# A change to a kernel

A Trainium2 kernel in Tile. Each change is traced through the code before it is run; then its result is given, and at the end why.

## The inputs

From the reference program:

~~~python
D_MODEL = 2048
BATCH = 1
SEQ = 256
DEPTH = 2
HEAD_DIM = 64
N_MIX_HEADS = D_MODEL // HEAD_DIM
A_HEADS = N_MIX_HEADS // 4
A_KV_HEADS = A_HEADS // 4
B_HEADS = N_MIX_HEADS // 4
C_HEADS = N_MIX_HEADS - A_HEADS - B_HEADS
C_KV_HEADS = C_HEADS // 4
A_W = A_HEADS * HEAD_DIM
A_KV_W = A_KV_HEADS * HEAD_DIM
B_W = B_HEADS * HEAD_DIM
C_W = C_HEADS * HEAD_DIM
C_KV_W = C_KV_HEADS * HEAD_DIM
MIX_WIDTH = A_W + B_W + C_W
IN_SIZES = [A_W, A_KV_W, A_KV_W, B_W, B_W, B_W, C_W, C_KV_W, C_KV_W]
IN_WIDTH = sum(IN_SIZES)
IN_SPLITS = [int(v) for v in np.cumsum(IN_SIZES)[:-1]]
WINDOW = 128
A_BLOCK = 128
T5_BUCKETS = 32
T5_MAX_DIST = 128
GRID_W = 64
NA_ROWS_MAX = 8
NA_COLS = 16
NA_QCOLS = 16
C_BLOCK = 128
ROPE_THETA = 10000.0
D_FF = 4 * D_MODEL
EPS = 1e-6
MASK_VALUE = -1e30
kernel_name = "hymba_style_hybrid_encoder"
_drawn_inputs = setup_inputs
def setup_inputs(seed: int = 0) -> dict:
    key = jax.random.key(seed)
    ks = jax.random.split(key, 16)
    f32 = jnp.float32
    def nrm(k, shape, scale):
        return jax.random.normal(k, shape, f32) * scale
    return {
        "x": nrm(ks[0], (BATCH, SEQ, D_MODEL), 1.0),
        "norm_mix": 1.0 + nrm(ks[1], (DEPTH, D_MODEL), 0.02),
        "w_in": nrm(ks[2], (DEPTH, D_MODEL, IN_WIDTH), D_MODEL ** -0.5),
        "a_sink": nrm(ks[3], (DEPTH, A_HEADS), 0.5),
        "t5_table": nrm(ks[4], (T5_BUCKETS, A_HEADS), 0.5),
        "b_rpb": nrm(ks[5], (DEPTH, B_HEADS, 2 * NA_ROWS_MAX - 1, 2 * NA_COLS - 1), 0.5),
        "c_q_gain": 1.0 + nrm(ks[6], (DEPTH, HEAD_DIM), 0.02),
        "c_k_gain": 1.0 + nrm(ks[7], (DEPTH, HEAD_DIM), 0.02),
        "out_gain_a": 1.0 + nrm(ks[8], (DEPTH, A_W), 0.02),
        "out_gain_b": 1.0 + nrm(ks[9], (DEPTH, B_W), 0.02),
        "out_gain_c": 1.0 + nrm(ks[10], (DEPTH, C_W), 0.02),
        "w_o": nrm(ks[11], (DEPTH, MIX_WIDTH, D_MODEL), MIX_WIDTH ** -0.5),
        "norm_mlp": 1.0 + nrm(ks[12], (DEPTH, D_MODEL), 0.02),
        "w_up": nrm(ks[13], (DEPTH, D_MODEL, D_FF), D_MODEL ** -0.5),
        "w_down": nrm(ks[14], (DEPTH, D_FF, D_MODEL), D_FF ** -0.5),
        "norm_final": 1.0 + nrm(ks[15], (D_MODEL,), 0.02),
    }
def setup_inputs(seed=0):
    import zlib
    import numpy as np
    out = dict(_drawn_inputs(seed))
    spreads = {}
    factors = {'a_sink': 8.0,
     'c_q_gain': 5.568,
     'c_k_gain': 5.201,
     'out_gain_a': 6.288,
     'out_gain_b': 6.2,
     'out_gain_c': 4.218,
     'norm_mlp': 3.061,
     'norm_final': 2.754}
    for name, (base, spread) in spreads.items():
        noise = np.random.default_rng([zlib.crc32(name.encode()), seed]).standard_normal(out[name].shape)
        drawn = base * np.exp(spread * noise) if base else spread * noise
        out[name] = __import__('jax').numpy.asarray(drawn.astype(out[name].dtype))
    for name, factor in factors.items():
        out[name] = (out[name] * factor).astype(out[name].dtype)
    return out
~~~

## The kernel

This version passes the check below. Parts that the changes do not touch are left out, as marked.

~~~python
from collections import deque
from contextlib import ExitStack, nullcontext
import numpy as np
import concourse.bass as bass
import concourse.tile as tile
from concourse import mybir
from concourse._compat import with_exitstack
from concourse.masks import make_identity
F32 = mybir.dt.float32
F32R = mybir.dt.float32r
AF = mybir.ActivationFunctionType
ALU = mybir.AluOpType
AX = mybir.AxisListType
P = 128
D = 2048
L = 2
NT = 2
DFF = 8192
EPS = 1e-6
NEG = -1e30
NKB = D // P
IN_CHUNKS = ("qa", "kva", "kvc", "qc0", "qc1", "vb", "b0", "b1")
OUT_ORDER = "ACB"
GROUP_BLOCKS = {"A": (0, 1), "B": (2, 3), "C": (4, 5, 6, 7)}
def f(ap):
    return ap.bitcast(F32)
@with_exitstack
def tile_trunk(ctx: ExitStack, tc: tile.TileContext, x_in, w_in, w_o, w_up, w_down,
               gains, rowp, t5, rpb, gfin, cst, onehot, out):
    nc = tc.nc
    LOOK_LOAD, LOOK_SPLIT, LOOK_PREP, BUDGET = 7, 2, 5, 2.2
    N_WARM = 6
    D_X, D_S, D_SS, D_T, D_PV, D_QK, D_RQ, D_RK, D_SQ, D_R = 6.0, 6.0, 7.0, 18.0, 6.0, 6.0, 24.0, 16.0, 6.0, 4.0
    cp = ctx.enter_context(tc.tile_pool(name="cp", bufs=1))
    wp = ctx.enter_context(tc.tile_pool(name="wp", bufs=1))
    dp = ctx.enter_context(tc.tile_pool(name="dp", bufs=1))
    sp = ctx.enter_context(tc.tile_pool(name="sp", bufs=1))
    pp = ctx.enter_context(tc.tile_pool(name="pp", bufs=1, space=bass.MemoryType.PSUM))
    drp = ctx.enter_context(tc.tile_pool(name="drp", bufs=1, space=bass.MemoryType.DRAM))
    uid = [0]
    def nm(s):
        uid[0] += 1
        return f"{s}_{uid[0]}"
    def big(dt, *shape):
        return dp.tile([P, *shape], dt, tag="big", bufs=24, name=nm("big"))
    def mid(dt, *shape):
        return dp.tile([P, *shape], dt, tag="mid", bufs=6, name=nm("mid"))
    def side(*shape):
        return sp.tile([P, 1024], F32, tag="side", bufs=4, name=nm("side"))
    def spare(dt, h):
        return wp.tile([P, 2, 512], dt, tag=f"spare{h}", bufs=1, name=nm("spare"))
    def small(n):
        return sp.tile([P, n], F32, tag="small", bufs=24, name=nm("sm"))
    def mm_bank():
        return pp.tile([P, 512], F32, tag="bank", bufs=6, name=nm("mm"))
    def tr_bank():
        return pp.tile([P, 512], F32, tag="bank", bufs=6, name=nm("tr"))
    def score_banks():
        return pp.tile([P, 4, 256], F32, tag="S", bufs=1, name=nm("S"))
    ident = cp.tile([P, P], F32, name="ident")
    make_identity(nc, ident)
    gn = cp.tile([P, L, 3, NKB], F32, name="gn")
    x = cp.tile([P, NT, D], F32, name="x")
    cs = cp.tile([P, 320], F32, name="cs")
# ... lines 65 to 67 left out
    rp = cp.tile([P, L, 136], F32, name="rp")
    full = cp.tile([P, P], F32, name="full")
    nc.vector.memset(full, 1.0)
    rrow = cp.tile([P, 256], F32, name="rrow")
    mhalf = cp.tile([P, 16], F32, name="mhalf")
    nc.vector.memset(mhalf, -0.5)
    zero1 = cp.tile([P, 1], F32, name="zero1")
    nc.vector.memset(zero1, 0.0)
    negsink = cp.tile([P, L, 8], F32, name="negsink")
    avec = drp.tile([8, 512], F32, name="avec")
    ctab, stab = {}, {}
    def load_x(c0, c1):
        nc.sync.dma_start(x[:, :, c0:c1], x_in[:, c0:c1].rearrange("(t p) d -> p t d", p=P))
    def setup_loads():
        nc.sync.dma_start(cs, cst)
        nc.sync.dma_start(rp, rowp.rearrange("p (l k) -> p l k", l=L))
    def setup_tables():
        nc.vector.tensor_scalar(negsink, rp[:, :, 0:8], -1.0, None, op0=ALU.mult)
        for l in range(L):
            nc.vector.tensor_scalar(rp[:, l, 8:72], rp[:, l, 8:72], 0.125, None, op0=ALU.mult)
            for which, off in (("q", 8), ("k", 72)):
                g = rp[:, l:l + 1, off:off + 64]
                c = cp.tile([P, NT, 64], F32, name=f"ctab_{which}{l}")
                s = cp.tile([P, NT, 64], F32, name=f"stab_{which}{l}")
# ... lines 92 to 97 left out
    def setup_avec():
        t5x = cp.tile([33, 8], F32, name="t5x")
        nc.vector.memset(t5x[32:33, :], NEG)
        nc.sync.dma_start(t5x[0:32, :], t5)
        oh = dp.tile([33, 512], F32, tag="mid", bufs=6, name="oh")
        nc.sync.dma_start(oh, onehot)
        avs = dp.tile([8, 512], F32, tag="mid", bufs=6, name="avs")
        def mm():
            avp = tr_bank()
            nc.tensor.matmul(avp[0:8, :], t5x, oh, start=True, stop=True)
            nc.vector.tensor_copy(avs, avp[0:8, :])
            nc.sync.dma_start(avec, avs)
        add(mm, cost=0.9, delay=15.0)
# ... lines 111 to 115 left out
    def pinned():
        es = ExitStack()
        if hook[0]:
            for ins in (last_pe[0], last_act[0]):
                if ins is not None:
                    es.enter_context(tc.issue_after(ins))
        return es
    class Piece:
        pass
    def add(fn, cost, after=(), delay=0, front=False):
        p = Piece()
        p.fn, p.cost, p.after, p.delay, p.at, p.done = fn, cost, after, delay, cur[0], None
        bgq.insert(0 if front else len(bgq), p)
        return p
    def emit(p):
        bgq.remove(p)
        cur[0] += p.cost
        p.done = cur[0]
        p.fn()
    def tick():
        cur[0] += 2.6
        spent = 0.0
        for p in list(bgq):
            if spent and spent + p.cost > BUDGET:
                break
            if any(q.done is None for q in p.after):
                continue
            t0 = max([q.done + d for q, d in zip(p.after, p.delay)]) if p.after else p.at + p.delay
            if t0 <= cur[0]:
                emit(p)
                spent += p.cost
    def need(flag):
        while flag not in flags:
            emit(bgq[0])
    def halves(rows):
        return rows.rearrange("p k (s c) -> p s k c", s=2)
    def hprep(key, gcol, j, hT, ss, done, fin_rs, queue=True):
        def sq(t):
            junk = mid(F32, 512)
            last_sq[0] = nc.scalar.activation(junk, x[:, t, j * 512:(j + 1) * 512], AF.Square, bias=zero1[:, 0:1],
                                              accum_out=ss[:, t * 4 + j:t * 4 + j + 1]).ins
            if (j, t) == (3, 1):
                fin_rs()
        def half(h):
            ps = tr_bank()
            psv = ps.rearrange("p (k t c) -> p k t c", k=2, t=NT)
# ... lines 162 to 177 left out
        def p(h):
            half(h)
            flags.add((done, 2 * j + h))
        def p1():
            p(1)
            sq(0)
            sq(1)
# ... lines 185 to 187 left out
        add(p1, 0.45, after=(a,), delay=(0,))
    def mean_eps(ss, n_in, scale):
        tot = small(2)
        nc.vector.tensor_reduce(tot, ss.rearrange("p (t j) -> p t j", t=2), axis=AX.X, op=ALU.add)
        ms = small(2)
        nc.vector.tensor_scalar(ms, tot, scale, EPS, op0=ALU.mult, op1=ALU.add)
        return ms
    def rsqrt(ms, n):
        r = small(n)
        nc.gpsimd.tensor_tensor(r, ms, mhalf[:, 0:n], op=ALU.pow)
        return r
    def q_transposes(src, pr0, qT):
        ps = tr_bank()
        psv = ps.rearrange("p (k t c) -> p k t c", k=2, t=NT)
# ... lines 202 to 205 left out
        for par in range(2):
            lo, hi = 64 * par, 64 * par + 64
            nc.scalar.copy(qT[0:64, par::2, :], psr[lo:hi, :, :])
        for par in range(2):
            lo, hi = 64 * par, 64 * par + 64
            nc.vector.tensor_sub(qT[64:128, par::2, :], psr[lo:hi, :, :], f(qT[0:64, par::2, :]))
    def k_transposes(src, pr0, npr, kh, kl):
        ps = tr_bank()
        psv = ps.rearrange("p (k t c) -> p k t c", k=2, t=NT)
# ... lines 215 to 220 left out
        for rows, z, par in parts:
            nc.scalar.copy(kh[rows, par::2, :], z)
        for rows, z, par in parts:
            nc.vector.tensor_sub(kl[rows, par::2, :], z, f(kh[rows, par::2, :]))
    def v_split(ps, parts, t, r):
        src = [ps[:, c0:c0 + nh * 64].rearrange("p (h d) -> p h d", h=nh) for c0, nh, _ in parts]
        for s, (_, _, V) in zip(src, parts):
            nc.scalar.activation(V[:, t, :, 0, :], s, AF.Copy, scale=r)
        for s, (_, _, V) in zip(src, parts):
            nc.vector.scalar_tensor_tensor(V[:, t, :, 1, :], s, r, f(V[:, t, :, 0, :]),
                                           op0=ALU.mult, op1=ALU.subtract)
    def rope(raw, H, which, l, outs):
# ... lines 233 to 245 left out
        t2 = big(F32, NT, H, 64)
# ... lines 247 to 258 left out
        r = sp.tile([P, n], F32, tag="rq", bufs=3, name=nm("rq"))
# ... lines 260 to 264 left out
    def queue_unit(u, *preps):
        after = list(preps) + last_s[-1:]
        sc = add(lambda: unit_scores(u), 0.87, after=after, delay=[D_S] * len(preps) + [D_SS])
        tr = add(lambda: unit_transp(u), 0.87, after=(sc,), delay=(D_T,))
        add(lambda: unit_pv(u), 0.87, after=(tr,), delay=(D_PV,))
        last_s.append(sc)
    def unit_scores(u):
        S = score_banks()
# ... lines 273 to 310 left out
    def unit_transp(u):
        u.ph = big(F32R, 2, 512)
        u.pl = big(F32R, 2, 512)
        for kb in range(2):
            ps = tr_bank()
            for s in range(4):
                c = u.col(s)
                nc.tensor.transpose(ps[:, c * P:(c + 1) * P], u.p[:, s, kb * P:(kb + 1) * P], ident)
            nc.scalar.copy(u.ph[:, kb, :], ps)
            nc.vector.tensor_sub(u.pl[:, kb, :], ps, f(u.ph[:, kb, :]))
    def unit_pv(u):
# ... lines 322 to 337 left out
        ot = dp.tile([64, 512], F32, tag="mid", bufs=6, name=nm("ot"))
        nc.scalar.copy(ot, ps[64:128, :])
        raw = u.raw()
        for par in range(2):
# ... lines 342 to 351 left out
    def mix_prep(l, grp, blk, raw, mixT, sqacc, done):
        m = big(F32R, 2, 2, 256)
        mixT[blk] = m
        for kk in range(2):
# ... lines 356 to 362 left out
        if first:
            acc = sp.tile([P, 256], F32, tag="sqacc", bufs=3, name=nm("sqacc"))
# ... lines 365 to 370 left out
        if blk == GROUP_BLOCKS[grp][-1]:
            add(lambda: mix_rs(l, grp, acc, done), 0.45, delay=D_SQ)
            flags.add(("mix", l, grp))
    def mix_rs(l, grp, acc, done):
        ps = tr_bank()
        for t in range(NT):
            nc.tensor.matmul(ps[:, t * 64:(t + 1) * 64], acc[:, t * P:(t + 1) * P], full[:, 0:64], start=True, stop=True)
        ms = small(2)
        nc.vector.tensor_scalar(ms, ps[:, 0:128].rearrange("p (t c) -> p t c", t=2)[:, :, 0],
                                1.0 / (256 * len(GROUP_BLOCKS[grp])), EPS, op0=ALU.mult, op1=ALU.add)
        done["r" + grp] = rsqrt(ms, 2)
        flags.add(("mixr", l, grp))
    steps = []
    class Step:
        def __init__(self, src, kk, n, pre, mm, fourth=True, loads=None, prep=None, raw=None, post=None):
            self.src, self.kk, self.n, self.pre, self.mm, self.fourth = src, kk, n, pre, mm, fourth
            self.loads, self.prep, self.raw, self.post = loads or [], prep, raw, post
    def mode_b(banks, h_tile, wh, wl, sub, first, last, n=512, blocks=(0, 1), lo_last=False):
        def one(t, i, part):
            kk = sub[i]
            a = h_tile[i][:, int(part == "lh"), kk, t * P:(t + 1) * P]
            return nc.tensor.matmul(banks[t][:, 0:n], a, (wl if part == "hl" else wh)[:, i, :],
                                    start=first and i == 0 and part == "hh",
                                    stop=last and i == len(sub) - 1 and part == stop).ins
        if hook[0]:
            stop = "hl"
            for part in ("hh", "lh", "hl"):
                with pinned():
                    ins = [one(t, i, part) for t in blocks for i in range(len(sub))]
                last_pe[0] = ins[-1]
                if part == "hh":
                    hook[0]()
            return
        if lo_last:
            stop = "hl"
            for part in ("hh", "lh", "hl"):
                for t in blocks:
                    for i in range(len(sub)):
                        one(t, i, part)
            return
        stop = "lh"
        for t in blocks:
            for i in range(len(sub)):
                for part in ("hh", "hl", "lh"):
                    one(t, i, part)
    state = {}
    def layer_steps(l):
        st = {"hT": [None] * 8, "ss": small(8), "mixT": [None] * 8, "sqacc": {}, "rg": {}, "V": {}, "q": {}, "k": {}}
        state[l] = st
        def rs_mix():
            st["r"] = rsqrt(mean_eps(st["ss"], 4, 1.0 / D), 2)
        def mlp_rs():
            r = rsqrt(mean_eps(st["ss2"], 4, 1.0 / D), 2)
            def rows():
                dg = mid(F32, 2, P)
                for t in range(NT):
                    nc.vector.tensor_scalar(dg[:, t, :], ident, r[:, t:t + 1], None, op0=ALU.mult)
                ps = tr_bank()
                for t in range(NT):
                    nc.tensor.matmul(ps[:, t * P:(t + 1) * P], full, dg[:, t, :], start=True, stop=True)
                nc.vector.tensor_copy(rrow, ps[:, 0:256])
                flags.add(("rrow", l))
            add(rows, 0.45, delay=D_R, front=True)
        st["rs_mix"] = rs_mix
        def proj_evac(name, banks):
# ... lines 436 to 446 left out
            elif name == "vb":
                V = [big(F32R, NT, 4, 2, 64) for _ in range(2)]
# ... lines 449 to 451 left out
            elif name == "kvc":
                raw = mid(F32, NT, 4, 64)
                V = big(F32R, NT, 4, 2, 64)
# ... lines 455 to 460 left out
                def outs(t, a, b):
                    nc.gpsimd.tensor_add(ks[:, t, :].rearrange("p (h d) -> p h d", h=4), a, b)
# ... lines 463 to 466 left out
            elif name in ("qc0", "qc1"):
# ... lines 468 to 472 left out
                def outs(t, a, b):
                    nc.gpsimd.tensor_add(qs[:, t, :].rearrange("p (h d) -> p h d", h=8), a, b)
# ... lines 475 to 477 left out
                for g in range(2):
                    qT = big(F32R, 4, 256)
                    pq = add(lambda g=g, qT=qT: q_transposes(qs, 2 * g, qT), 0.45, delay=D_RQ)
                    for qb in range(2):
                        c0 = qb * 8 + 4 * g
                        queue_unit(g_unit(l, st, "C", 2 * i + g, qb, qT, kh, kl, st["V"]["C"],
                                          rq=rq[:, c0:c0 + 4]), pq, st["kC"])
            elif name == "qa":
                qs = big(F32, NT, 512)
                for t in range(NT):
                    nc.scalar.activation(qs[:, t, :], banks[t], AF.Copy, scale=r[:, t:t + 1])
                st["q"]["A"], st["qA"] = [], []
                for g in range(2):
                    qT = big(F32R, 4, 256)
                    st["q"]["A"].append(qT)
                    st["qA"].append(add(lambda g=g, qT=qT: q_transposes(qs, 2 * g, qT), 0.45, delay=D_QK))
            else:
                ks = mid(F32, NT, P)
                V = mid(F32R, NT, 2, 2, 64)
                for t in range(NT):
                    nc.scalar.activation(ks[:, t, :], banks[t][:, 0:P], AF.Copy, scale=r[:, t:t + 1])
                    v_split(banks[t], [(128, 2, V)], t, r[:, t:t + 1])
                kh, kl = mid(F32R, 2, 256), mid(F32R, 2, 256)
                pk = add(lambda: k_transposes(ks, 0, 1, kh, kl), 0.3, delay=D_QK)
                for g in range(2):
                    bias = bias_a(g)
# ... lines 504 to 506 left out
        for name in IN_CHUNKS:
            wide = name != "kva"
            nk = 2 if wide else 4
            nst = NKB // nk
            n = 512 if wide else 256
            box = {}
            for k in range(nst):
                src = w_in[l, ti]
                ti += 1
                def pre(k=k, nk=nk):
                    need((("mix", l), (k * nk + nk - 1) // 2))
                def mm(wh, wl, k=k, nk=nk, nst=nst, n=n, box=box, name=name):
                    if k == 0:
                        box["b"] = [mm_bank(), mm_bank()]
                    hts = [halves(st["hT"][(k * nk + i) // 2]) for i in range(nk)]
                    mode_b(box["b"], hts, wh, wl, [(k * nk + i) % 2 for i in range(nk)], k == 0, k == nst - 1, n)
                    if k == nst - 1:
                        proj_evac(name, box["b"])
                steps.append(Step(src, nk, n, pre, mm))
        st["hT2"], st["ss2"] = [None] * 8, small(8)
        i = 0
        for grp in OUT_ORDER:
            blks = GROUP_BLOCKS[grp]
            for j in range(4):
                box = {}
                for bi, blk in enumerate(blks):
                    src = w_o[l, i]
                    i += 1
                    def pre(grp=grp):
                        need(("mix", l, grp))
                    def mm(wh, wl, grp=grp, j=j, bi=bi, blk=blk, nb=len(blks), box=box):
                        if bi == 0:
                            box["b"] = [mm_bank(), mm_bank()]
                        mode_b(box["b"], [st["mixT"][blk]] * 2, wh, wl, [0, 1], bi == 0, bi == nb - 1)
                        if bi == nb - 1:
                            need(("mixr", l, grp))
                            r = st["rg"]["r" + grp]
                            for t in range(NT):
                                xs = x[:, t, j * 512:(j + 1) * 512]
                                nc.vector.scalar_tensor_tensor(xs, box["b"][t], r[:, t:t + 1], xs,
                                                               op0=ALU.mult, op1=ALU.add)
                            if grp == OUT_ORDER[-1]:
                                hprep(l, 2, j, st["hT2"], st["ss2"], ("mlp", l), mlp_rs)
                    steps.append(Step(src, 2, 512, pre, mm))
        uT, sT = {}, {}
        def up_steps(g):
            out_, evacs = [], []
            for q in range(4 * g, 4 * g + 4):
                box = {}
                def evac(q=q, box=box):
                    need(("rrow", l))
                    a = mid(F32, 2, 256)
                    for i in range(2):
                        nc.scalar.copy(a[:, i, :], box["b"][i][:, 256:512])
                        nc.vector.tensor_add(a[:, i, :], a[:, i, :], box["b"][i][:, 0:256])
                    nc.vector.scalar_tensor_tensor(
                        a, a, 0.0, rrow.rearrange("p (o c) -> p o c", o=1).to_broadcast([P, 2, 256]),
                        op0=ALU.max, op1=ALU.mult)
                    nc.scalar.activation(a, a, AF.Square, bias=zero1[:, 0:1])
                    u = big(F32R, 2, 2, 256)
                    nc.scalar.copy(u[:, 0], a)
                    nc.vector.tensor_sub(u[:, 1], a, f(u[:, 0]))
                    uT[q] = u
                    if q < 28:
                        sums_of(q, a)
                for s in range(4):
                    def pre(s=s):
                        need((("mlp", l), 2 * s + 1))
                    def mm(wh, wl, s=s, q=q, box=box, evac=evac):
                        if s == 0:
                            box["b"] = [mm_bank(), mm_bank()]
                        for kk in range(4):
                            ht = st["hT2"][2 * s + kk // 2][:, kk % 2, :]
                            for fs in range(2):
                                nc.tensor.matmul(box["b"][fs], wh[:, kk, fs * P:(fs + 1) * P], ht,
                                                 start=s == 0 and kk == 0, stop=False, skip_group_check=True)
                        for kk in range(4):
                            ht = st["hT2"][2 * s + kk // 2][:, kk % 2, :]
                            for fs in range(2):
                                nc.tensor.matmul(box["b"][fs][:, 0:256], wl[:, kk, fs * P:(fs + 1) * P], ht[:, 0:256],
                                                 start=False, stop=s == 3 and kk == 3, skip_group_check=True)
                        if s == 3 and q > 0:
                            evac()
                    out_.append(Step(w_up[l, q * 4 + s], 4, 256, pre, mm, fourth=False,
                                     post=evacs[0] if (q, s) == (1, 0) else None))
                    if s == 0:
                        evacs.append(evac)
            return out_
        def sums_of(q, a):
            v = a.rearrange("p k (t c) -> p (k t) c", t=2)
            sm = mid(F32, 4, P)
            a11, a21, a12 = v[:, 0, :], v[:, 1, :], v[:, 2, :]
            nc.vector.tensor_sub(sm[:, 0:2, :], v[:, 0:4:3, :], v[:, 1:2, :].to_broadcast([P, 2, P]))
            nc.vector.scalar_tensor_tensor(sm[:, 2, :], sm[:, 1, :], -1.0, a11, op0=ALU.mult, op1=ALU.subtract)
            nc.vector.scalar_tensor_tensor(sm[:, 3, :], sm[:, 2, :], -1.0, a12, op0=ALU.mult, op1=ALU.subtract)
            t = big(F32R, 2, 4, P)
            nc.scalar.copy(t[:, 0], sm)
            nc.vector.tensor_sub(t[:, 1], sm, f(t[:, 0]))
            sT[q] = t
        def down_steps(g, js):
            out_ = []
            for j in js:
                box = {}
                for k in range(4):
                    def mm(wh, wl, j=j, k=k, box=box):
                        if k == 0:
                            box["b"] = [mm_bank(), mm_bank()]
                            box["w"] = []
                        final = l == L - 1 and g == 7 and j == 3
                        hts = [uT[4 * g + k]] * 2
                        mode_b(box["b"], hts, wh, wl, [0, 1], k == 0, k == 3, blocks=(0,) if final else (0, 1),
                               lo_last=g < 7)
                        box["w"].append((hts, wh, wl))
                        if k < 3:
                            return
                        def evac(t):
                            xs = x[:, t, j * 512:(j + 1) * 512]
                            nc.vector.tensor_add(xs, xs, box["b"][t])
                        if final:
                            evac(0)
                            final_block(0)
                            tail = [mm_bank(), mm_bank()]
                            for c in range(2):
                                cols = slice(c * 256, c * 256 + 256)
                                for i, (hts, vh, vl) in enumerate(box["w"]):
                                    mode_b([None, tail[c]], hts, vh[:, :, cols], vl[:, :, cols], [0, 1],
                                           i == 0, i == 3, n=256, blocks=(1,))
                                xs = x[:, 1, 1536 + c * 256:1792 + c * 256]
                                nc.vector.tensor_add(xs, xs, tail[c][:, 0:256])
                                square_cols(1, 1536 + c * 256, 256, fin["ss"][:, 7 + c:8 + c])
                            final_block(1)
                            return
                        evac(0)
                        evac(1)
                        if g == 7:
                            layer_end(l, j)
                    out_.append(Step(w_down[l, (g * 4 + j) * 4 + k], 2, 512, None, mm, fourth=g == 7))
            return out_
        def strassen_steps(g):
            raw, t2, box = {}, {}, {}
            def src(par, j, h):
                return w_down[l, g * 16 + (par * 2 + j) * 2 + h]
            def left(name, q):
                if name[0] == "A":
                    t, kk = int(name[1]) - 1, int(name[2]) - 1
                    return [uT[q][:, i, kk, t * P:(t + 1) * P] for i in range(2)]
                return [sT[q][:, i, "3124".index(name[1]), :] for i in range(2)]
            def evac(bank, t, j, sign):
                xs = x[:, t, j * 512:(j + 1) * 512]
                op = nc.vector.tensor_add if sign > 0 else nc.vector.tensor_sub
                op(xs, xs, bank)
            plan = [("P1", "A11", "a", True, (0, 0, 1)), ("P6", "S2", "a", False, (1, 0, 1)),
                    ("P7", "S3", "d", True, (1, 1, -1)), ("P5", "S1", "a", False, (1, 1, -1)),
                    ("P3", "S4", "a", False, (0, 1, -1)), ("P2", "A12", "b", True, (0, 0, 1)),
                    ("P4", "A22", "d", False, (1, 0, 1))]
            out_ = []
            for name, lf, bk, fresh, dst in plan:
                for h in range(2):
                    def mm(wh, wl, name=name, lf=lf, bk=bk, fresh=fresh, dst=dst, h=h):
                        if (name, h) == ("P1", 0):
                            pair = score_banks().rearrange("p (b i) n -> p b (i n)", i=2)
                            box["a"], box["d"] = pair[:, 0], pair[:, 1]
                        if (name, h) == ("P2", 0):
                            box["b"] = mm_bank()
                        o = box[bk]
                        ops = [left(lf, 2 * h + i + 4 * g) for i in range(2)]
                        for a, w in ((0, wh), (1, wh), (0, wl)):
                            for i in range(2):
                                nc.tensor.matmul(o, ops[i][a], w[:, i, :], skip_group_check=True,
                                                 start=fresh and h == 0 and i == 0 and a == 0 and w is wh,
                                                 stop=h == 1 and i == 1 and w is wl)
                        if h == 1:
                            evac(o, *dst)
                    loads, prep, get = [], None, None
                    if name == "P1":
                        loads = [(("B11", h), src(0, 0, h), lambda h=h: spare(F32, h))]
                        get = lambda h=h: raw["B11", h]
                    elif name == "P6":
                        loads = [(("B12", h), src(0, 1, h), None), (("B22", h), src(1, 1, h), None)]
                        def prep(h=h):
                            nc.vector.tensor_add(raw["B11", h], raw["B11", h], raw["B12", h])
                            t2[h] = big(F32, 2, 512)
                            nc.vector.tensor_add(t2[h], raw["B22", h], raw["B11", h])
                        get = lambda h=h: t2[h]
                    elif name == "P7":
                        def prep(h=h):
                            nc.vector.tensor_add(raw["B12", h], raw["B12", h], raw["B22", h])
                        get = lambda h=h: raw["B12", h]
                    elif name == "P5":
                        get = lambda h=h: raw["B11", h]
                    elif name == "P3":
                        get = lambda h=h: raw["B22", h]
                    elif name == "P2":
                        loads = [(("B21", h), src(1, 0, h), None)]
                        get = lambda h=h: raw["B21", h]
                    else:
                        def prep(h=h):
                            nc.vector.tensor_add(t2[h], raw["B21", h], t2[h])
                        get = lambda h=h: t2[h]
                    stp = Step(None, 2, 512, None, mm, fourth=False, prep=prep, raw=get,
                               loads=[(raw, k, v, w) for k, v, w in loads])
                    out_.append(stp)
            return out_
        steps.extend(up_steps(0))
        for g in range(7):
            ss = down_steps(g, (2, 3)) + up_steps(g + 1)
            hs = strassen_steps(g)
            order = [0, 0]
            for p_ in range(7):
                order += [1, 0, 1] + ([0, 0] + [0] * (p_ in (1, 3, 5)) if p_ < 6 else [])
            assert order.count(0) == len(ss) and order.count(1) == len(hs), (order.count(0), order.count(1))
            steps.extend(hs.pop(0) if o else ss.pop(0) for o in order)
        steps.extend(down_steps(7, range(4)))
    def layer_end(l, j):
        if l + 1 < L:
            st = state[l + 1]
            hprep(l + 1, 0, j, st["hT"], st["ss"], ("mix", l + 1), st["rs_mix"])
        else:
            final_chunk(j)
    fin = {}
    def final_chunk(j):
        if not fin:
            fin["ss"] = small(9)
            fin["g"] = [big(F32, 1024) for _ in range(2)]
            for h in range(2):
                nc.sync.dma_start(fin["g"][h], gfin[:, h * 1024:(h + 1) * 1024])
        for t in range(NT):
            square(j, t)
            xs = x[:, t, j * 512:(j + 1) * 512]
            nc.gpsimd.tensor_mul(xs, xs, fin["g"][j // 2][:, (j % 2) * 512:(j % 2) * 512 + 512])
    def square(j, t):
        square_cols(t, j * 512, 512, fin["ss"][:, t * 4 + j:t * 4 + j + 1])
    def square_cols(t, c, n, acc):
        junk = mid(F32, 512)
        nc.scalar.activation(junk[:, 0:n], x[:, t, c:c + n], AF.Square, bias=zero1[:, 0:1], accum_out=acc)
    def final_block(t):
        if t == 0:
            square(3, t)
        tot = small(1)
        nc.vector.tensor_reduce(tot, fin["ss"][:, 4 * t:4 * t + 4 + t], axis=AX.X, op=ALU.add)
        ms = small(1)
        nc.vector.tensor_scalar(ms, tot, 1.0 / D, EPS, op0=ALU.mult, op1=ALU.add)
        r = rsqrt(ms, 1)
        o = out[t * P:(t + 1) * P, :]
        nc.scalar.activation(x[:, t, 1024:1536], x[:, t, 1024:1536], AF.Copy, scale=r)
        xs = x[:, t, 1536:2048]
        nc.vector.scalar_tensor_tensor(xs, xs, r, fin["g"][1][:, 512:1024], op0=ALU.mult, op1=ALU.mult)
        nc.scalar.dma_start(o[:, 1024:2048], x[:, t, 1024:2048])
        nc.vector.tensor_scalar(x[:, t, 0:1024], x[:, t, 0:1024], r, None, op0=ALU.mult)
        nc.sync.dma_start(o[:, 0:1024], x[:, t, 0:1024])
    def bias_a(kv):
        pair = []
        for h in range(2):
            tb = side()[:, 0:768].rearrange("p (h k) -> p h k", h=2)
            nc.sync.dma_start(tb, bass.AP(tensor=avec.tensor, offset=avec.offset + (kv * 4 + 2 * h) * 512,
                                          ap=[[1, P], [512, 2], [1, 384]]))
            pair.append(tb)
        return pair
    def g_unit(l, st, kind, kv, qb, qT, kh, kl, V, bias=None, rq=None):
        u = Unit()
        u.rq = rq
        u.kind, u.l, u.kv, u.qb, u.qT, u.kh, u.kl, u.V = kind, l, kv, qb, qT, kh, kl, V
        u.slot = lambda s: (s, kv, qb)
        u.col = lambda s: s
        u.bias = lambda b: bias[b][:, :, qb * P:qb * P + 256][:, :, ::-1]
        u.last = qb == 1
        key = ("raw", kind, kv)
        def raw():
            if key not in st:
                st[key] = mid(F32, 2, 256)
            return st[key]
        u.raw = raw
        blk = kv + GROUP_BLOCKS[kind][0]
        u.finish = lambda r: mix_prep(l, kind, blk, r, st["mixT"], st["sqacc"], st["rg"])
        return u
    def b_unit(l, st, h0, qT, kh, kl):
        u = Unit()
        u.kind, u.l, u.qT, u.kh, u.kl = "B", l, qT, kh, kl
        hq = h0 % 4
        u.slot = lambda s: (hq + s % 2, hq + s % 2, s // 2)
        u.col = lambda s: (s % 2) * 2 + s // 2
        u.vh = [hq, hq + 1]
        tc_ = big(F32, 2, 6, 64)
        for h in range(2):
            tb = side()
            for rr in range(2):
                off = ((l * 8 + h0 + h) * 15 + rr + 4) * 127
                nc.sync.dma_start(tb[64 * rr:64 * rr + 64, 0:699], bass.AP(
                    tensor=rpb.tensor, offset=rpb.offset + off, ap=[[1, 64], [1, 699]]))
            nc.gpsimd.tensor_add(tc_[:, h], tb[:, 0:762].rearrange("p (a b) -> p a b", b=127)[:, :, 0:64],
                                 mask_b.rearrange("p (o d) -> p o d", o=1).to_broadcast([P, 6, 64]))
        tf = tc_.rearrange("p h a b -> p h (a b)")
        u.bias = lambda b: tf[:, :, b * P:b * P + 256][:, :, ::-1]
        blk = h0 // 4
        key = ("raw", "B", blk)
        u.blk = (h0 // 2) % 2
        u.last = u.blk == 1
        def raw():
            if key not in st:
                st[key] = mid(F32, 2, 256)
            return st[key]
        u.raw = raw
# ... lines 809 to 814 left out
    fourth = [0]
    def load(i, halves=False):
        s = steps[i]
        for d, key, src, make in s.loads:
# ... lines 819 to 823 left out
        w = wp.tile([P, s.kk, s.n], F32, tag="wraw", bufs=5, name=nm("wraw"))
        src = s.src.rearrange("p (k n) -> p k n", k=s.kk)
# ... lines 826 to 828 left out
    def split(i):
# ... lines 830 to 834 left out
        else:
            h = wp.tile([P, s.kk, s.n], F32R, tag="whi", bufs=3, name=nm("whi"))
            lo = wp.tile([P, s.kk, s.n], F32R, tag="wlo", bufs=3, name=nm("wlo"))
# ... lines 838 to 844 left out
    warm = cp.tile([P, 512], F32R, name="warm")
# ... lines 846 to 857 left out
    prep = [hprep(0, 0, j, st0["hT"], st0["ss"], ("mix", 0), st0["rs_mix"], queue=False) for j in range(4)]
# ... lines 859 to 865 left out
    for i, s in enumerate(steps):
# ... lines 867 to 871 left out
        if i < 8:
            def between(i=i):
                todo = [lambda: split(i + 1)] + [lambda: prep[(i + 1) // 2][0]((i + 1) % 2)] * (i < 7)
                for fn in todo if i else todo[::-1]:
                    with pinned():
                        fn()
                for j, t in ([((i - 1) // 2, (i - 1) % 2)] if i else []) + ([(3, 1)] if i == 7 else []):
                    with pinned():
                        prep[j][1](t)
                    last_act[0] = last_sq[0]
            hook[0] = between
            ns = i + 2
        while ns < min(len(steps), i + LOOK_SPLIT + (not s.fourth)):
            split(ns)
            ns += 1
        while npr < min(len(steps), i + LOOK_PREP):
            if steps[npr].prep:
                steps[npr].prep()
            npr += 1
        s.mm(hi_t.pop(i), lo_t.pop(i))
        hook[0] = None
        if s.post:
            s.post()
# ... lines 895 to 901 left out
def _bucket_onehot():
    rel = 255 - np.arange(512)
    n = np.abs(rel)
    nf = np.maximum(n, 1).astype(np.float32)
    large = 8 + (np.log(nf / np.float32(8)) / np.float32(np.log(16.0)) * np.float32(8) + np.float32(1e-5)).astype(np.int32)
    large = np.minimum(large, 15)
    b = np.where(rel > 0, 16, 0) + np.where(n < 8, n, large)
    b = np.where(n <= 128, b, 32)
    return (np.arange(33)[:, None] == b[None, :]).astype(np.float32)
def _consts():
    c = np.zeros((P, 320), np.float32)
    tok = np.arange(256)
    freqs = np.float32(10000.0) ** (-np.arange(0, 32, 2, dtype=np.float32) / np.float32(32))
    for t in range(NT):
        tk = tok[t * P:(t + 1) * P]
        for ax, pos in ((0, tk // 64), (1, tk % 64)):
            ang = pos.astype(np.float32)[:, None] * freqs[None, :]
            co, si = np.cos(ang.astype(np.float64)), np.sin(ang.astype(np.float64))
            o = t * 64 + ax * 32
# ... lines 921 to 924 left out
    col = np.arange(P) % 64
    start = np.clip(col - 8, 0, 48)[:, None]
    key = 63 - np.arange(64)[None, :]
    c[:, 256:320] = np.where((key >= start) & (key < start + 16), 0.0, NEG)
    return c
def _in_columns():
    r = np.arange
    qa, ka, va, qb, kb, vb, qc, kc, vc = 0, 512, 640, 768, 1280, 1792, 2304, 3328, 3584
    cols = {
        "vb": r(vb, vb + 512),
        "b0": np.concatenate([r(qb, qb + 256), r(kb, kb + 256)]),
        "b1": np.concatenate([r(qb + 256, qb + 512), r(kb + 256, kb + 512)]),
        "kvc": r(kc, vc + 256),
        "qc0": r(qc, qc + 512),
        "qc1": r(qc + 512, qc + 1024),
        "qa": r(qa, qa + 512),
        "kva": r(ka, va + 128),
    }
    return [cols[n] for n in IN_CHUNKS]
def _pack(w, nk):
    K, n = w.shape
    return w.reshape(K // (P * nk), nk, P, n).transpose(0, 2, 1, 3).reshape(K // (P * nk), P, nk * n)
def _pack_down(w, g):
    plain = [_pack(w[:, j * 512:(j + 1) * 512], 2) for j in range(4)]
    if g < 7:
        b = w.reshape(8, P, D)
        plain[0:2] = [np.stack([b[[4 * h + par, 4 * h + par + 2], :, j * 512:(j + 1) * 512].transpose(1, 0, 2).reshape(P, 1024)
                                for j in range(2) for h in range(2)]) for par in range(2)]
    return np.concatenate(plain)
def _pack_inputs(inp):
    a = {k: np.asarray(v) for k, v in inp.items()}
    cols = _in_columns()
    o = {}
    o["x"] = a["x"].reshape(256, D)
    o["w_in"] = np.stack([np.concatenate([_pack(a["w_in"][l][:, c], 2 if len(c) == 512 else 4) for c in cols])
                          for l in range(L)])
    rows = {"A": 0, "B": 512, "C": 1024}
    width = {"A": 512, "B": 512, "C": 1024}
    o["w_o"] = np.stack([np.concatenate([
        _pack(a["w_o"][l][rows[g]:rows[g] + width[g], j * 512:(j + 1) * 512], 2)
        for g in OUT_ORDER for j in range(4)]) for l in range(L)])
    o["w_up"] = np.stack([np.concatenate([_pack(a["w_up"][l][:, q * 256:(q + 1) * 256], 4) for q in range(32)])
                          for l in range(L)])
    o["w_down"] = np.stack([np.concatenate([_pack_down(a["w_down"][l][g * 1024:(g + 1) * 1024], g) for g in range(8)])
                            for l in range(L)])
    og = np.concatenate([a["out_gain_a"], a["out_gain_b"], a["out_gain_c"]], axis=1)
    gains = np.stack([a["norm_mix"], og, a["norm_mlp"]], axis=1)
    o["gains"] = gains.reshape(L, 3, NKB, P).transpose(3, 0, 1, 2).reshape(P, L * 3 * NKB)
    rowp = np.concatenate([a["a_sink"], a["c_q_gain"], a["c_k_gain"]], axis=1)
    o["rowp"] = np.broadcast_to(rowp.reshape(1, L * 136), (P, L * 136))
    o["t5"] = a["t5_table"]
    fl = a["b_rpb"][:, :, ::-1, ::-1]
    o["rpb"] = np.pad(fl, ((0, 0), (0, 0), (0, 0), (48, 48))).reshape(L * 8, 15 * 127)
    o["gfin"] = np.broadcast_to(a["norm_final"].reshape(1, D), (P, D))
    o["cst"] = _consts()
    o["onehot"] = _bucket_onehot()
    return {k: np.ascontiguousarray(v) for k, v in o.items()}
_ORDER = ["x", "w_in", "w_o", "w_up", "w_down", "gains", "rowp", "t5", "rpb", "gfin", "cst", "onehot"]
_OUTS = [((256, D), "float32")]
def _build(nc, packed):
    from concourse import mybir as _mybir
    args, arrays = [], {}
    for name in _ORDER:
        a = packed[name]
        arrays[f"in_{name}_dram"] = a
        args.append(nc.dram_tensor(f"in_{name}_dram", a.shape, _mybir.dt.from_np(a.dtype), kind="ExternalInput").ap())
    for i, (shape, dtype) in enumerate(_OUTS):
        dt = _mybir.dt.from_np(np.dtype(dtype))
        args.append(nc.dram_tensor(f"out_{i}_dram", shape, dt, kind="ExternalOutput").ap())
# ... lines 994 to 996 left out
def kernel(**inputs):
    import concourse.bacc as _bacc
    from concourse.bass_utils import run_bass_kernel_spmd as _run
    nc = _bacc.Bacc("TRN2", target_bir_lowering=False, num_devices=1)
    arrays = _build(nc, _pack_inputs(inputs))
    r = _run(nc, [arrays], core_ids=[0])
    return r.results[0]["out_0_dram"].reshape(1, 256, D)
~~~

## The check

Each version is built for the chip and then run in the instruction-level simulator with its race detector on. The run must end, and the outputs must be finite and agree with the reference within bounds. A version can fail by a data race, a semaphore race, a deadlock, NaN or inf, wrong values, a read of memory that it has not written, or a refusal by the build. The simulator fills memory that was never written with NaN and refuses most reads of bytes that still belong to an earlier tile. Tile gives a tile its slot at its first write; tiles of one tag take their slots in the order in which the code first writes them, while other ready work may be reordered; a deadlock over slots is found when the kernel is built.

## Change 1, to the kernel above

~~~diff
--- before.py
+++ after.py
@@ -557,15 +557,16 @@
                     need(("rrow", l))
                     a = mid(F32, 2, 256)
                     for i in range(2):
-                        nc.scalar.copy(a[:, i, :], box["b"][i][:, 256:512])
-                        nc.vector.tensor_add(a[:, i, :], a[:, i, :], box["b"][i][:, 0:256])
+                        nc.scalar.copy(a[:, 1 - i, :], box["b"][i][:, 256:512])
+                        nc.vector.tensor_add(a[:, 1 - i, :], a[:, 1 - i, :], box["b"][i][:, 0:256])
                     nc.vector.scalar_tensor_tensor(
                         a, a, 0.0, rrow.rearrange("p (o c) -> p o c", o=1).to_broadcast([P, 2, 256]),
                         op0=ALU.max, op1=ALU.mult)
                     nc.scalar.activation(a, a, AF.Square, bias=zero1[:, 0:1])
-                    u = big(F32R, 2, 2, 256)
-                    nc.scalar.copy(u[:, 0], a)
-                    nc.vector.tensor_sub(u[:, 1], a, f(u[:, 0]))
+                    u = big(F32R, 2, 512)
+                    n, af = 384 if q < 28 else 512, a.rearrange("p k c -> p (k c)")
+                    nc.scalar.copy(u[:, 0, 0:n], af[:, 0:n])
+                    nc.vector.tensor_sub(u[:, 1, 0:n], af[:, 0:n], f(u[:, 0, 0:n]))
                     uT[q] = u
                     if q < 28:
                         sums_of(q, a)
@@ -595,17 +596,17 @@
         def sums_of(q, a):
             v = a.rearrange("p k (t c) -> p (k t) c", t=2)
             sm = mid(F32, 4, P)
-            a11, a21, a12 = v[:, 0, :], v[:, 1, :], v[:, 2, :]
-            nc.vector.tensor_sub(sm[:, 0:2, :], v[:, 0:4:3, :], v[:, 1:2, :].to_broadcast([P, 2, P]))
-            nc.vector.scalar_tensor_tensor(sm[:, 2, :], sm[:, 1, :], -1.0, a11, op0=ALU.mult, op1=ALU.subtract)
+            a12, a11 = v[:, 0, :], v[:, 2, :]
+            nc.vector.tensor_sub(sm[:, 0:2, :], v[:, 1:3, :], v[:, 3:4, :].to_broadcast([P, 2, P]))
+            nc.vector.scalar_tensor_tensor(sm[:, 2, :], sm[:, 0, :], -1.0, a11, op0=ALU.mult, op1=ALU.subtract)
             nc.vector.scalar_tensor_tensor(sm[:, 3, :], sm[:, 2, :], -1.0, a12, op0=ALU.mult, op1=ALU.subtract)
             t = big(F32R, 2, 4, P)
             nc.scalar.copy(t[:, 0], sm)
             nc.vector.tensor_sub(t[:, 1], sm, f(t[:, 0]))
             sT[q] = t
-        def down_steps(g, js):
+        def down_steps(g):
             out_ = []
-            for j in js:
+            for j in range(4):
                 box = {}
                 for k in range(4):
                     def mm(wh, wl, j=j, k=k, box=box):
@@ -613,9 +614,8 @@
                             box["b"] = [mm_bank(), mm_bank()]
                             box["w"] = []
                         final = l == L - 1 and g == 7 and j == 3
-                        hts = [uT[4 * g + k]] * 2
-                        mode_b(box["b"], hts, wh, wl, [0, 1], k == 0, k == 3, blocks=(0,) if final else (0, 1),
-                               lo_last=g < 7)
+                        hts = [uT[4 * g + k].rearrange("p s (k c) -> p s k c", k=2)] * 2
+                        mode_b(box["b"], hts, wh, wl, [1, 0], k == 0, k == 3, blocks=(0,) if final else (0, 1))
                         box["w"].append((hts, wh, wl))
                         if k < 3:
                             return
@@ -629,7 +629,7 @@
                             for c in range(2):
                                 cols = slice(c * 256, c * 256 + 256)
                                 for i, (hts, vh, vl) in enumerate(box["w"]):
-                                    mode_b([None, tail[c]], hts, vh[:, :, cols], vl[:, :, cols], [0, 1],
+                                    mode_b([None, tail[c]], hts, vh[:, :, cols], vl[:, :, cols], [1, 0],
                                            i == 0, i == 3, n=256, blocks=(1,))
                                 xs = x[:, 1, 1536 + c * 256:1792 + c * 256]
                                 nc.vector.tensor_add(xs, xs, tail[c][:, 0:256])
@@ -640,25 +640,27 @@
                         evac(1)
                         if g == 7:
                             layer_end(l, j)
-                    out_.append(Step(w_down[l, (g * 4 + j) * 4 + k], 2, 512, None, mm, fourth=g == 7))
+                    out_.append(Step(w_down[l, (g * 4 + j) * 4 + k], 2, 512, None, mm))
             return out_
-        def strassen_steps(g):
-            raw, t2, box = {}, {}, {}
+        def strassen_steps(g, half):
+            raw, t2, box, done = {}, {}, {}, set()
             def src(par, j, h):
-                return w_down[l, g * 16 + (par * 2 + j) * 2 + h]
+                return w_down[l, g * 16 + half * 8 + (par * 2 + j) * 2 + h]
             def left(name, q):
                 if name[0] == "A":
-                    t, kk = int(name[1]) - 1, int(name[2]) - 1
-                    return [uT[q][:, i, kk, t * P:(t + 1) * P] for i in range(2)]
-                return [sT[q][:, i, "3124".index(name[1]), :] for i in range(2)]
+                    b = ("12", "22", "11").index(name[1:]) * P
+                    return [uT[q][:, i, b:b + P] for i in range(2)]
+                return [sT[q][:, i, "1324".index(name[1]), :] for i in range(2)]
             def evac(bank, t, j, sign):
-                xs = x[:, t, j * 512:(j + 1) * 512]
-                op = nc.vector.tensor_add if sign > 0 else nc.vector.tensor_sub
-                op(xs, xs, bank)
-            plan = [("P1", "A11", "a", True, (0, 0, 1)), ("P6", "S2", "a", False, (1, 0, 1)),
-                    ("P7", "S3", "d", True, (1, 1, -1)), ("P5", "S1", "a", False, (1, 1, -1)),
-                    ("P3", "S4", "a", False, (0, 1, -1)), ("P2", "A12", "b", True, (0, 0, 1)),
-                    ("P4", "A22", "d", False, (1, 0, 1))]
+                xs = x[:, t, half * 1024 + j * 512:half * 1024 + (j + 1) * 512]
+                c = mid(F32, 512)
+                nc.scalar.copy(c, bank)
+                op = nc.gpsimd.tensor_add if sign > 0 else nc.gpsimd.tensor_sub
+                op(xs, xs, c)
+            plan = [("P1", "A11", "a", True, (0, 0, 1)), ("P7", "S3", "d", True, (1, 1, -1)),
+                    ("P6", "S2", "a", False, (1, 0, 1)), ("P2", "A12", "b", True, (0, 0, 1)),
+                    ("P5", "S1", "a", False, (1, 1, -1)), ("P4", "A22", "d", False, (1, 0, 1)),
+                    ("P3", "S4", "a", False, (0, 1, -1))]
             out_ = []
             for name, lf, bk, fresh, dst in plan:
                 for h in range(2):
@@ -681,42 +683,48 @@
                     if name == "P1":
                         loads = [(("B11", h), src(0, 0, h), lambda h=h: spare(F32, h))]
                         get = lambda h=h: raw["B11", h]
-                    elif name == "P6":
+                    elif name == "P7":
                         loads = [(("B12", h), src(0, 1, h), None), (("B22", h), src(1, 1, h), None)]
                         def prep(h=h):
+                            assert ("P1", h) in done
                             nc.vector.tensor_add(raw["B11", h], raw["B11", h], raw["B12", h])
+                            nc.vector.tensor_add(raw["B12", h], raw["B12", h], raw["B22", h])
+                        get = lambda h=h: raw["B12", h]
+                    elif name == "P6":
+                        def prep(h=h):
                             t2[h] = big(F32, 2, 512)
                             nc.vector.tensor_add(t2[h], raw["B22", h], raw["B11", h])
                         get = lambda h=h: t2[h]
-                    elif name == "P7":
-                        def prep(h=h):
-                            nc.vector.tensor_add(raw["B12", h], raw["B12", h], raw["B22", h])
-                        get = lambda h=h: raw["B12", h]
                     elif name == "P5":
                         get = lambda h=h: raw["B11", h]
                     elif name == "P3":
                         get = lambda h=h: raw["B22", h]
                     elif name == "P2":
                         loads = [(("B21", h), src(1, 0, h), None)]
+                        def prep(h=h):
+                            assert ("P6", h) in done
+                            nc.gpsimd.dma_start(t2[h], src(1, 0, h).rearrange("p (k n) -> p k n", k=2),
+                                                accum_op=ALU.add)
                         get = lambda h=h: raw["B21", h]
                     else:
-                        def prep(h=h):
-                            nc.vector.tensor_add(t2[h], raw["B21", h], t2[h])
                         get = lambda h=h: t2[h]
-                    stp = Step(None, 2, 512, None, mm, fourth=False, prep=prep, raw=get,
+                    def operand(get=get, key=(name, h)):
+                        done.add(key)
+                        return get()
+                    stp = Step(None, 2, 512, None, mm, fourth=False, prep=prep, raw=operand,
                                loads=[(raw, k, v, w) for k, v, w in loads])
                     out_.append(stp)
             return out_
         steps.extend(up_steps(0))
         for g in range(7):
-            ss = down_steps(g, (2, 3)) + up_steps(g + 1)
-            hs = strassen_steps(g)
+            ss = up_steps(g + 1)
+            hs = strassen_steps(g, 0) + strassen_steps(g, 1)
             order = [0, 0]
-            for p_ in range(7):
-                order += [1, 0, 1] + ([0, 0] + [0] * (p_ in (1, 3, 5)) if p_ < 6 else [])
+            for p_ in range(14):
+                order += [1, 0, 1] + [0] * (p_ == 6) if p_ < 13 else [1, 1]
             assert order.count(0) == len(ss) and order.count(1) == len(hs), (order.count(0), order.count(1))
             steps.extend(hs.pop(0) if o else ss.pop(0) for o in order)
-        steps.extend(down_steps(7, range(4)))
+        steps.extend(down_steps(7))
     def layer_end(l, j):
         if l + 1 < L:
             st = state[l + 1]
@@ -945,12 +953,12 @@
     K, n = w.shape
     return w.reshape(K // (P * nk), nk, P, n).transpose(0, 2, 1, 3).reshape(K // (P * nk), P, nk * n)
 def _pack_down(w, g):
-    plain = [_pack(w[:, j * 512:(j + 1) * 512], 2) for j in range(4)]
-    if g < 7:
-        b = w.reshape(8, P, D)
-        plain[0:2] = [np.stack([b[[4 * h + par, 4 * h + par + 2], :, j * 512:(j + 1) * 512].transpose(1, 0, 2).reshape(P, 1024)
-                                for j in range(2) for h in range(2)]) for par in range(2)]
-    return np.concatenate(plain)
+    if g == 7:
+        return np.concatenate([_pack(w[:, j * 512:(j + 1) * 512], 2) for j in range(4)])
+    b = w.reshape(8, P, D)
+    return np.stack([b[[4 * h + par, 4 * h + par + 2], :, (2 * half + j) * 512:(2 * half + j + 1) * 512]
+                     .transpose(1, 0, 2).reshape(P, 1024)
+                     for half in range(2) for par in range(2) for j in range(2) for h in range(2)])
 def _pack_inputs(inp):
     a = {k: np.asarray(v) for k, v in inp.items()}
     cols = _in_columns()
~~~

### Trace

1. Hunks in order.
- Up evac: `a` blocks stored at `1 - i`; `u` becomes `big(F32R, 2, 512)`, with only `0:n` written (n=384 for q<28).
- `sums_of`: new indices into `v`; `sm` order changes. Tags mid and big.
- `down_steps`: only g=7 remains; `uT` viewed as (k c), `sub` is `[1, 0]`, `lo_last` dropped.
- `strassen_steps(g, half)`: new `src` index, `left` slices, evac through a mid tile and GpSimd, new plan order over banks a, d, b.
- Preps: the B11 sum moves to P7, where the B12 sum already was, t2 stays in P6, and B21 is added into t2 by a GpSimd DMA with `accum_op`. `done` asserts are added.
- Schedule: 16 up steps against 28 Strassen steps. `_pack_down` is repacked to match.

2. Layout of `a`. With i=0 going to slot 1 and i=1 to slot 0, the flat 512 columns are [kk1 t0, kk1 t1, kk0 t0, kk0 t1], which is A12, A22, A11, A21. `left` uses `("12", "22", "11").index(...) * P`: A12 at 0, A22 at 128, A11 at 256. The highest column read is 383, and n=384 covers it for q<28. Is A21 or another unwritten column read? `down_steps(7)` reads all 512, but only for q=28..31, where n=512. No unwritten bytes are read.

3. `sums_of`. `v[:, 1:3, :]` minus `v[:, 3:4, :]` gives sm0 = A22−A21 and sm1 = A11−A21. The old code had S1 = A22−A21 in slot 1 and S3 = A11−A21 in slot 0. The lookup changed from "3124" to "1324", so S1 maps to 0 and S3 to 1. sm2 = −sm0−A11 is the old S2, because the input switched from slot 1 to slot 0 along with S1. sm3 = −sm2−A12 is unchanged. Values agree.

4. `down_steps(7)`. `sub = [1, 0]`: weight block i=0 pairs with stored block 1, which is original kk=0. The same list is used in the tail call. `one` indexes `[:, part, kk, cols]` on the 4-D view, which matches. g=7 previously had `lo_last=False` and `fourth=True`; the defaults give the same.

5. Plan order. Bank a takes P1, P6, P5, P3, in the old relative order, with evacuations to (0,0), (1,0), (1,1), (0,1). Bank d takes P7 then P4, and b takes P2. Only P1, P7 and P2 start a bank, at h=0, i=0, hh. a and d are `pair[:, 0]` and `pair[:, 1]`, 2 KiB each, so P7's start clears d alone; the Trainium skill confines a `first_mm` clear to the one bank. P4 accumulates on d with no other start there in between.

6. PSUM reuse. Half 1's P1 needs tag S (bufs 1) after half 0's P3 h1 evac. The P3 copy is emitted at index 22 and the new first write at index 24, so the wait points backwards.

7. Evac. `nc.scalar.copy(c, bank)` reads PSUM on ScalarE, which is allowed; `nc.gpsimd.tensor_add/sub(xs, xs, c)` touches only SBUF, so the no-PSUM rule for GpSimd holds. `c` is 512 fp32 = 2 KiB, the size of other mid tiles, and dies after one read. The column base `half*1024 + j*512` covers 0..2047 over both halves. Tile orders these writes to `x` against the VectorE adds of g=7.

8. Schedule count. The conditional binds loosest, so p<13 gives `[1,0,1]` plus one extra 0 at p=6, and p=13 gives `[1,1]`. Zeros: 2+13+1 = 16. Ones: 28. The assertion holds. Indices: P1 2,4; P7 5,7; P6 8,10; P2 11,13; P5 14,16; P4 17,19; P3 20,22; half 1 P1 24,26; P7 27,29; P6 30,32; P2 33,35; P5 36,38; P4 39,41; P3 42,43.

9. Preps against splits. At step i, splits reach i+2 (`fourth` false) and preps then reach i+4. P7 h0 (5) preps at i=1, while P1 h0 (2) splits by i=0. P7 h1 (7): i=3 against i=2. Half 1: 27 at 23 against 24 at 22. P2 h0 (11): i=7 against P6 h0 (8) at i=6; 13: 9 against 8; 33: 29 against 28; 35: 31 against 30. All asserts hold if `split` calls `s.raw`; those lines are left out, though the unchanged mechanism of `raw=get` must call it there.

10. Operand algebra. P7 prep: B11 += B12, then B12 += B22. P6 prep: t2 = B22 + (B11+B12). P5 reads B11+B12, P3 the untouched B22, P4 t2+B21. P6's prep comes after P7's for the same h (4 after 1, 6 after 3). Each operand equals the old one.

11. The accumulating DMA. Is it legal, and ordered? It is issued on `nc.gpsimd`, both sides fp32 [P,2,512]; the Trainium skill gives accumulate to the GpSimd path only. It warns that an accumulate beside another access to the same bytes loses writes: t2's writers are the VectorE add and this DMA, its readers the P6 and P4 splits. P6's split is emitted earlier, P4 h0's at i=15, later, so Tile's tracked hazards serialise all four. Each destination element is named once.

12. Slots of big (24). In steady state, taking eight hT2 tiles (`half` is partly left out): 8 + 4 u + 4 s = 16. Evacs land at indices 6, 18, 28 and 40, each adding 2. Half 0's t2 tiles are gone by P4's splits. Half 1's t2 arrive at i=26 and 28, so after index 28 the count is 16+6+2 = 24, exactly full. Does index 40 overflow? P4's splits free both t2 by i=39, and P4 h0 (39) frees u[4g] and u[4g+1]; the count is then about 20+2. It fits. Where loads with `None` live is left out, so their pool cannot be counted.

13. Spare tags (bufs 1). Taking loads about 7 steps ahead, half 1's B11 h0 load comes near i=17. The last read of the old one is P5 h0's split at i=12, and P5 h1's at 14 against a load near 19. Any wait points backwards.

14. Packing. The new stack order is half, par, j, h, index `half*8 + (par*2+j)*2 + h`, matching `src`. Rows 4h+par and 4h+par+2 are kk=par of q=2h and 2h+1, matching `2 * h + i + 4 * g`. Group 7 gives 4×4 = 16 slabs, so `np.concatenate` sees equal shapes.

15. Precision. Columns 1024..2047 now go through the Strassen form already used for 0..1023, with the same hi/lo terms. Some added rounding is expected, of a kind the passing version already shows on the other half.

16. Weighing: no certain fault was found. The riskiest new access is the `accum_op` DMA into `t2[h]`, closed by `assert ("P6", h) in done` together with tracked dependencies on t2. The residual risks are the exactly full big pool beside unseen load lines, and the error bound. A pass is forecast.

Verdict before the run: it passes the check (chance of passing: 82 in 100).

### Result

The version passed the check. It also gave the right result on a Trainium2 chip.

## Why change 1 passed

A near version was refused by the build:

~~~text
ValueError: I-3914 (InstTensorTensor): ins[1], tensor 'S_769_3871', is in PSUM, which the Pool engine (nc.gpsimd) cannot read or write, and the compiler refuses it. Issue this instruction on nc.vector or nc.scalar, or give it a tensor in SBUF
  line 1001, in _build: tile_trunk(tc, *args)
  line 897, in tile_trunk: s.mm(hi_t.pop(i), lo_t.pop(i))
  line 679, in mm: evac(o, *dst)
  line 657, in evac: op(xs, xs, bank)
~~~

From that version to this one:

~~~diff
--- before.py
+++ after.py
@@ -654,6 +654,8 @@
             def evac(bank, t, j, sign):
                 xs = x[:, t, half * 1024 + j * 512:half * 1024 + (j + 1) * 512]
+                c = mid(F32, 512)
+                nc.scalar.copy(c, bank)
                 op = nc.gpsimd.tensor_add if sign > 0 else nc.gpsimd.tensor_sub
-                op(xs, xs, bank)
+                op(xs, xs, c)
             plan = [("P1", "A11", "a", True, (0, 0, 1)), ("P7", "S3", "d", True, (1, 1, -1)),
                     ("P6", "S2", "a", False, (1, 0, 1)), ("P2", "A12", "b", True, (0, 0, 1)),
~~~

The change moves the Strassen evacuation onto GpSimd: `op = nc.gpsimd.tensor_add if sign > 0 else nc.gpsimd.tensor_sub`. Its source `bank` is PSUM: `box["a"]` and `box["d"]` are halves of `score_banks()`, and `box["b"]` is a `mm_bank()`. The Trainium skill's PSUM page says GpSimd cannot touch PSUM, and the message states the same rule.

The line that keeps this version legal is `nc.scalar.copy(c, bank)` into `c = mid(F32, 512)`. ScalarE may read PSUM, and `op(xs, xs, c)` then sees SBUF only.

The near version lacked both lines and issued `op(xs, xs, bank)`. The build refused it, naming `ins[1]`, tensor `'S_769_3871'`, in PSUM. The name begins with the S tag's prefix, and the first evacuation emitted is P1's from bank a, so the refused operand is very likely `box["a"]`.

Before the change, `op` was `nc.vector.tensor_add` or `nc.vector.tensor_sub`, and VectorE may take one tensor input from PSUM; the engine choice protected the direct read.

The other delicate edit, the `accum_op=ALU.add` DMA into `t2[h]`, is on the GpSimd queue, where the skill allows accumulation. `assert ("P6", h) in done` keeps it after P6's operand is taken. The version also gave the right result on the chip.

The trace in hindsight. Step 7 decided it: it names the ScalarE copy and the SBUF-only operand, the exact lines the near version lacked.

Step 12's count holds: P4 sits at 39 and 41, and a split runs two steps ahead, so its splits are emitted at i=37 and 39. "P4 h0 (39) frees u[4g] and u[4g+1]" also holds, because P3 reads S4 from `sT`, not u.



Steps 9, 12 and 13 leaned on left-out `split`, `half` and `load` lines. The pass settles the build's slot doubt and step 15's error bound for the checked inputs.

To carry over. When elementwise work moves from VectorE to GpSimd, trace every operand to its pool: a PSUM operand must first be copied to SBUF by ScalarE or VectorE.
